# A change to a kernel

A Trainium2 kernel in Tile. Each change is traced through the code before it is run; then its result is given, and at the end why.

## The reference

~~~python
import math
import jax, jax.numpy as jnp
from jax import lax
import numpy as np
D_MODEL = 1024
BATCH = 1
SEQ = 512
DEPTH = 2
N_A = DEPTH // 2
N_B = DEPTH - N_A
Q_BLOCK = 128
RMS_EPS = 1e-6
FOX_HEADS = 16
FOX_HEAD_DIM = D_MODEL // FOX_HEADS
FOX_WIDTH = FOX_HEADS * FOX_HEAD_DIM
MLA_HEADS = 16
MLA_NOPE = 64
MLA_ROPE = 32
MLA_V = 64
KV_RANK = 4 * MLA_V
Q_RANK = 12 * MLA_V
ROPE_THETA = 10000.0
D_FF = ((8 * D_MODEL // 3 + 255) // 256) * 256
kernel_name = "yoco_fox_mla_hybrid"
def rmsnorm(x, g):
    xf = x.astype(jnp.float32)
    inv = lax.rsqrt(jnp.mean(xf * xf, axis=-1, keepdims=True) + RMS_EPS)
    return (xf * inv).astype(x.dtype) * g
def rope(x, positions):
    d = x.shape[-1]
    inv_freq = ROPE_THETA ** (-jnp.arange(0, d // 2, dtype=jnp.float32) * 2.0 / d)
    ang = positions.astype(jnp.float32)[..., None] * inv_freq
    cos = jnp.cos(ang)[:, :, None, :]
    sin = jnp.sin(ang)[:, :, None, :]
    xf = x.astype(jnp.float32)
    x1, x2 = xf[..., : d // 2], xf[..., d // 2:]
    out = jnp.concatenate([x1 * cos - x2 * sin, x1 * sin + x2 * cos], axis=-1)
    return out.astype(x.dtype)
def causal_block_attention(q, k, v, scale, log_f_cum=None):
    B, S, H, dq = q.shape
    nb = S // Q_BLOCK
    qb = q.reshape(B, nb, Q_BLOCK, H, dq).transpose(1, 0, 2, 3, 4)
    k_pos = jnp.arange(S)
    if log_f_cum is not None:
        cq_blocks = log_f_cum.reshape(B, nb, Q_BLOCK, H).transpose(1, 0, 2, 3)
        ck = log_f_cum.transpose(0, 2, 1)
    else:
        cq_blocks, ck = None, None
    def one_block(args):
        i, q_blk, cq = args
        s = jnp.einsum('bqhd,bkhd->bhqk', q_blk, k,
                       preferred_element_type=jnp.float32) * scale
        if cq is not None:
            s = s + (cq.transpose(0, 2, 1)[..., None] - ck[:, :, None, :])
        q_pos = i * Q_BLOCK + jnp.arange(Q_BLOCK)
        mask = k_pos[None, :] <= q_pos[:, None]
        s = jnp.where(mask[None, None], s, -jnp.inf)
        p = jax.nn.softmax(s, axis=-1)
        return jnp.einsum('bhqk,bkhd->bqhd', p.astype(v.dtype), v)
    out = lax.map(one_block, (jnp.arange(nb), qb, cq_blocks))
    return out.transpose(1, 0, 2, 3, 4).reshape(B, S, H, v.shape[-1])
def fox_attention(xn, w_in, b_f, w_o):
    B, S, _ = xn.shape
    proj = xn @ w_in
    q = proj[..., :FOX_WIDTH].reshape(B, S, FOX_HEADS, FOX_HEAD_DIM)
    k = proj[..., FOX_WIDTH:2 * FOX_WIDTH].reshape(B, S, FOX_HEADS, FOX_HEAD_DIM)
    v = proj[..., 2 * FOX_WIDTH:3 * FOX_WIDTH].reshape(B, S, FOX_HEADS, FOX_HEAD_DIM)
    f_logit = proj[..., 3 * FOX_WIDTH:] + b_f
    log_f = jax.nn.log_sigmoid(f_logit.astype(jnp.float32))
    cum = jnp.cumsum(log_f, axis=1)
    o = causal_block_attention(q, k, v, 1.0 / math.sqrt(FOX_HEAD_DIM), cum)
    return o.reshape(B, S, FOX_WIDTH) @ w_o
def mla_shared_kv(h, positions, kv_norm, w_kv_a, ckv_norm, w_uk, w_uv):
    B, S, _ = h.shape
    hn = rmsnorm(h, kv_norm)
    a = hn @ w_kv_a
    c_kv = rmsnorm(a[..., :KV_RANK], ckv_norm)
    k_rope = rope(a[..., KV_RANK:][:, :, None, :], positions)
    k_nope = jnp.einsum('bsr,rhd->bshd', c_kv, w_uk)
    v = jnp.einsum('bsr,rhd->bshd', c_kv, w_uv)
    k = jnp.concatenate(
        [k_nope, jnp.broadcast_to(k_rope, (B, S, MLA_HEADS, MLA_ROPE))], axis=-1)
    return k, v
def mla_attention(xn, positions, k, v, w_dq, cq_norm, w_uq, w_o):
    B, S, _ = xn.shape
    c_q = rmsnorm(xn @ w_dq, cq_norm)
    q = (c_q @ w_uq).reshape(B, S, MLA_HEADS, MLA_NOPE + MLA_ROPE)
    q = jnp.concatenate([q[..., :MLA_NOPE], rope(q[..., MLA_NOPE:], positions)], axis=-1)
    o = causal_block_attention(q, k, v, 1.0 / math.sqrt(MLA_NOPE + MLA_ROPE))
    return o.reshape(B, S, MLA_HEADS * MLA_V) @ w_o
def swiglu(xn, w_gate, w_up, w_down):
    return (jax.nn.silu(xn @ w_gate) * (xn @ w_up)) @ w_down
def setup_inputs(seed: int = 0) -> dict:
    key = jax.random.key(seed)
    ks = jax.random.split(key, 24)
    def nrm(k, shape, fan_in):
        return jax.random.normal(k, shape, jnp.float32) * (fan_in ** -0.5)
    def gain(k, shape):
        return 1.0 + 0.02 * jax.random.normal(k, shape, jnp.float32)
    x = jax.random.normal(ks[0], (BATCH, SEQ, D_MODEL), jnp.float32)
    positions = jnp.broadcast_to(jnp.arange(SEQ, dtype=jnp.int32), (BATCH, SEQ))
    return {
        "x": x,
        "positions": positions,
        "attn_norm": gain(ks[1], (DEPTH, D_MODEL)),
        "ffn_norm": gain(ks[2], (DEPTH, D_MODEL)),
        "w_gate": nrm(ks[3], (DEPTH, D_MODEL, D_FF), D_MODEL),
        "w_up": nrm(ks[4], (DEPTH, D_MODEL, D_FF), D_MODEL),
        "w_down": nrm(ks[5], (DEPTH, D_FF, D_MODEL), D_FF),
        "fox_w_in": nrm(ks[6], (N_A, D_MODEL, 3 * FOX_WIDTH + FOX_HEADS), D_MODEL),
        "fox_b_f": 3.0 + 0.5 * jax.random.normal(ks[7], (N_A, FOX_HEADS), jnp.float32),
        "fox_w_o": nrm(ks[8], (N_A, FOX_WIDTH, D_MODEL), FOX_WIDTH),
        "kv_norm": gain(ks[9], (D_MODEL,)),
        "w_kv_a": nrm(ks[10], (D_MODEL, KV_RANK + MLA_ROPE), D_MODEL),
        "ckv_norm": gain(ks[11], (KV_RANK,)),
        "w_uk": nrm(ks[12], (KV_RANK, MLA_HEADS, MLA_NOPE), KV_RANK),
        "w_uv": nrm(ks[13], (KV_RANK, MLA_HEADS, MLA_V), KV_RANK),
        "mla_w_dq": nrm(ks[14], (N_B, D_MODEL, Q_RANK), D_MODEL),
        "cq_norm": gain(ks[15], (N_B, Q_RANK)),
        "mla_w_uq": nrm(ks[16], (N_B, Q_RANK, MLA_HEADS * (MLA_NOPE + MLA_ROPE)), Q_RANK),
        "mla_w_o": nrm(ks[17], (N_B, MLA_HEADS * MLA_V, D_MODEL), MLA_HEADS * MLA_V),
        "final_norm": gain(ks[18], (D_MODEL,)),
    }
def reference(x, positions, attn_norm, ffn_norm, w_gate, w_up, w_down,
              fox_w_in, fox_b_f, fox_w_o, kv_norm, w_kv_a, ckv_norm, w_uk, w_uv,
              mla_w_dq, cq_norm, mla_w_uq, mla_w_o, final_norm):
    h = x
    k_shared, v_shared = None, None
    for l in range(DEPTH):
        if l == N_A:
            k_shared, v_shared = mla_shared_kv(h, positions, kv_norm, w_kv_a,
                                               ckv_norm, w_uk, w_uv)
        xn = rmsnorm(h, attn_norm[l])
        if l < N_A:
            h = h + fox_attention(xn, fox_w_in[l], fox_b_f[l], fox_w_o[l])
        else:
            j = l - N_A
            h = h + mla_attention(xn, positions, k_shared, v_shared,
                                  mla_w_dq[j], cq_norm[j], mla_w_uq[j], mla_w_o[j])
        h = h + swiglu(rmsnorm(h, ffn_norm[l]), w_gate[l], w_up[l], w_down[l])
    return rmsnorm(h, final_norm)
_drawn_inputs = setup_inputs
def setup_inputs(seed=0):
    import zlib
    import numpy as np
    out = dict(_drawn_inputs(seed))
    spreads = {}
    factors = {'attn_norm': 4.637,
     'ffn_norm': 2.735,
     'kv_norm': 8.0,
     'ckv_norm': 8.0,
     'cq_norm': 8.0,
     'final_norm': 2.908}
    for name, (base, spread) in spreads.items():
        noise = np.random.default_rng([zlib.crc32(name.encode()), seed]).standard_normal(out[name].shape)
        drawn = base * np.exp(spread * noise) if base else spread * noise
        out[name] = __import__('jax').numpy.asarray(drawn.astype(out[name].dtype))
    for name, factor in factors.items():
        out[name] = (out[name] * factor).astype(out[name].dtype)
    return out
~~~

## The kernel

This version passes the check below. Parts that the changes do not touch are left out, as marked.

~~~python
import math
from contextlib import ExitStack
import concourse.bass as bass
import concourse.tile as tile
from concourse import mybir
from concourse.masks import make_identity
from concourse._compat import with_exitstack
F32 = mybir.dt.float32
F32R = mybir.dt.float32r
BF16 = mybir.dt.bfloat16
I32 = mybir.dt.int32
AF = mybir.ActivationFunctionType
ALU = mybir.AluOpType
AX = mybir.AxisListType
P = 128
S = 512
NB = S // P
D = 1024
KT = D // P
FF = 2816
FT = FF // P
H = 16
NPAIR = H // 2
HD = 64
FOXW = H * HD
NOPE = 64
ROPE = 32
QW = NOPE + ROPE
KVR = 256
QR = 768
QT = QR // P
EPS = 1e-6
BIG = 1e30
CH = 1152
RND = 1.5 * 2.0 ** 23
TWO_PI = 2.0 * math.pi
def _two_pi_parts():
    import numpy as np
    parts, rest = [], TWO_PI
    for _ in range(3):
        m, e = math.frexp(rest)
        p = math.floor(math.ldexp(m, 12)) * math.ldexp(1.0, e - 12)
        parts.append(float(np.float32(p)))
        rest -= p
    parts.append(float(np.float32(rest)))
    return parts
# ... lines 47 to 55 left out
):
    nc = tc.nc
    PE, ACT, DVE, POOL, SP = nc.tensor, nc.scalar, nc.vector, nc.gpsimd, nc.sync
    const = ctx.enter_context(tc.tile_pool(name="const", bufs=1))
    wp = ctx.enter_context(tc.tile_pool(name="wp", bufs=3))
    big = ctx.enter_context(tc.tile_pool(name="big", bufs=2))
    tmp = ctx.enter_context(tc.tile_pool(name="tmp", bufs=4))
    small = ctx.enter_context(tc.tile_pool(name="small", bufs=8))
    PS = bass.MemoryType.PSUM
    ps_mm = ctx.enter_context(tc.tile_pool(name="ps_mm", bufs=2, space=PS))
    ps_s = ctx.enter_context(tc.tile_pool(name="ps_s", bufs=3, space=PS))
    ps_t = ctx.enter_context(tc.tile_pool(name="ps_t", bufs=2, space=PS))
    ps_o = ctx.enter_context(tc.tile_pool(name="ps_o", bufs=1, space=PS))
    def bank(pool, name):
        return pool.tile([P, 512], F32, name=name, tag="bank")
    dense_i = [0]
    def dense_bank():
        dense_i[0] += 1
        return bank(ps_mm if dense_i[0] % 5 < 2 else ps_s, "dn")
    def tmp_tile(name):
        return tmp.tile([P, 512], F32, name=name, tag="tmp")
    def kslice(w, c0, c1, k0=0, k1=None):
        v = w.rearrange("(k p) c -> p k c", p=P)
        return v[:, k0:(v.shape[1] if k1 is None else k1), c0:c1]
    def plain(n, shared=False):
        def f(stage, hi, lo):
            for a in range(0, n, 512):
                b = min(a + 512, n)
                ACT.copy(out=hi[:, a:b], in_=stage[:, a:b])
                (POOL if shared and a else DVE).tensor_tensor(
                    out=lo[:, a:b], in0=stage[:, a:b], in1=hi.bitcast(F32)[:, a:b], op=ALU.subtract)
        return f
    def gained(nk, nc_, gcol):
        def f(stage, hi, lo):
            for k in range(nk):
                sl = slice(k * nc_, (k + 1) * nc_)
                ACT.activation(out=hi[:, sl], in_=stage[:, sl], func=AF.Copy, scale=gcol(k))
                DVE.scalar_tensor_tensor(out=lo[:, sl], in0=stage[:, sl], scalar=gcol(k),
                                         in1=hi.bitcast(F32)[:, sl], op0=ALU.mult, op1=ALU.subtract)
        return f
# ... lines 96 to 99 left out
    def spec(key, dmas, split):
        specs.append((key, dmas, split))
    def _dma(i):
        st = wp.tile([P, CH], F32, name="wstage", tag="ws", bufs=2)
# ... lines 104 to 114 left out
    def _split(i):
        hi = wp.tile([P, CH], F32R, name="whi", tag="wh")
        lo = wp.tile([P, CH], F32R, name="wlo", tag="wl")
        specs[i][2](stages.pop(i), hi, lo)
        splits[i] = (hi, lo)
    def advance(i):
        while ctr["dma"] < min(i + 3, len(specs)):
            while ctr["split"] < ctr["dma"] - 1:
                _split(ctr["split"])
                ctr["split"] += 1
            _dma(ctr["dma"])
            ctr["dma"] += 1
        while ctr["split"] < min(i + 2, len(specs)):
            _split(ctr["split"])
            ctr["split"] += 1
    def getw(key):
        i = ctr["get"]
        assert specs[i][0] == key, (specs[i][0], key)
        advance(i)
        ctr["get"] += 1
        return splits.pop(i)
    FOX_PAIRS = [6, 7, 0, 1, 2, 3, 4, 5]
    FOX_QUADS = [3, 0, 1, 2]
    def spec_cols(key, w, c0, n=P, nk=KT, gain=None, shared=False):
        spec(key, [(0, (nk, n), kslice(w, c0, c0 + n))],
             plain(nk * n, shared) if gain is None else gained(nk, n, gain))
    w_in = fox_w_in[0]
    def spec_fox_qk(pp):
        spec_cols(("q", pp), w_in, pp * P, shared=True)
        spec_cols(("k", pp), w_in, FOXW + pp * P, shared=True)
    def spec_fox_v(qd):
        n = 272 if qd == 3 else 256
        for hf in range(2):
            c0 = 2 * FOXW + qd * 256
            spec(("v", qd, hf), [(0, (4, n), kslice(w_in, c0, c0 + n, 4 * hf, 4 * hf + 4))],
                 plain(4 * n, qd != 3))
# ... lines 151 to 161 left out
    def spec_ffn_up(l):
        for m in range(FT):
            spec_cols(("g", l, m), w_gate[l], m * P)
            spec_cols(("u", l, m), w_up[l], m * P)
    DK = [(0, 8), (8, 15), (15, 22)]
# ... lines 167 to 171 left out
    gain_t = const.tile([P, P], F32, name="gain_t")
    def gcol(base):
        return lambda k: gain_t[:, base + k:base + k + 1]
    G_ATTN, G_FFN, G_KV, G_CKV, G_CQ = 0, 16, 32, 40, 42
    for hf in range(2):
        spec(("kva", hf), [(0, (4, KVR + ROPE), kslice(w_kv_a, 0, KVR + ROPE, 4 * hf, 4 * hf + 4))],
             gained(4, KVR + ROPE, gcol(G_KV + 4 * hf)))
    for m in range(QT):
        spec_cols(("dq", m), mla_w_dq[0], m * P, gain=gcol(G_ATTN + 8))
    uk_f = w_uk.rearrange("r h d -> r (h d)")
    uv_f = w_uv.rearrange("r h d -> r (h d)")
    def spec_uk(pp):
        spec_cols(("uk", pp), uk_f, pp * P, nk=2)
    def spec_uv(qd):
        spec_cols(("uv", qd), uv_f, qd * 256, n=256, nk=2)
    def spec_uq(qd):
        def f(stage, hi, lo):
            s4 = stage.rearrange("p (k h c) -> p k h c", k=3, h=4)
            hf = hi.bitcast(F32)
            for c0, n in ((0, NOPE), (NOPE, ROPE)):
                off = 4 * c0
                sel = lambda t: t.rearrange("p (k c) -> p k c", k=3)[:, :, off:off + 4 * n].rearrange(
                    "p k (h c) -> p k h c", h=4)
                src = s4[:, :, :, c0:c0 + n]
                for k in range(3):
                    ACT.copy(out=sel(hi)[:, k], in_=src[:, k])
                    DVE.tensor_tensor(out=sel(lo)[:, k], in0=src[:, k], in1=sel(hf)[:, k], op=ALU.subtract)
        for hf_ in range(2):
            spec(("uq", qd, hf_), [(0, (3, 4 * QW), kslice(mla_w_uq[0], qd * 4 * QW, (qd + 1) * 4 * QW,
                                                          3 * hf_, 3 * hf_ + 3))], f)
    spec_uk(0)
    spec_uq(0)
    spec_uv(0)
    for i in range(NPAIR):
        qd = i // 2
        if i % 2 == 0:
            spec_uk(i + 1)
            if qd < 3:
                spec_uq(qd + 1)
        elif qd < 3:
            spec_uk(i + 1)
            spec_uv(qd + 1)
    for m in range(KT):
        spec_cols(("mwo", m), mla_w_o[0], m * P)
    spec_ffn_up(1)
    for hf in range(2):
        for k in range(0, FT, 2):
            spec(("d1", hf, k), [(0, (2, 512), kslice(w_down[1], hf * 512, hf * 512 + 512, k, k + 2))], plain(1024))
    ident = const.tile([P, P], F32, name="ident")
    make_identity(nc, ident)
    grow = tmp_tile("grow")
    POOL.memset(grow[:, 0:P], 0.0)
    def load_gains(base, src):
        ACT.dma_start(out=grow[base:base + src.shape[0], 0:P], in_=src)
    warm = tmp.tile([P, S], BF16, name="warm", tag="tmp")
    DVE.memset(warm, 0.0)
    idle = small.tile([P, 1], F32, name="idle", tag="idle", bufs=1)
    POOL.memset(idle, 0.0)
    def preload(func, after):
        ACT.activation(out=idle, in_=after, func=func, scale=0.0)
    preload(AF.Exp, idle)
    def gain_columns(lo, hi):
        pg = bank(ps_o, "pg")
        if lo == G_ATTN:
            for _ in range(9):
                PE.matmul(pg, lhsT=warm[:, 0:P], rhs=warm, start=True, stop=True)
        PE.transpose(pg[:, 0:P], grow[:, 0:P], ident)
        DVE.tensor_copy(out=gain_t[:, lo:hi], in_=pg[:, lo:hi])
    SP.dma_start(out=grow[0:16, 0:P], in_=attn_norm.rearrange("l (k p) -> (l k) p", p=P))
    xtok = big.tile([P, NB, D], F32, name="xtok", tag="big")
    xv = x[0].rearrange("(b p) d -> p b d", p=P)
    for c in range(4):
        SP.dma_start(out=xtok[:, :, c * 256:(c + 1) * 256], in_=xv[:, :, c * 256:(c + 1) * 256])
        if c == 1:
            _dma(0)
            ctr["dma"] = 1
    _dma(1)
    ctr["dma"] = 2
    gain_columns(G_ATTN, G_FFN)
    mask = const.tile([P, S], F32, name="mask")
    POOL.memset(mask, 0.0)
    POOL.affine_select(out=mask[:, S - P:S], in_=mask[:, S - P:S], pattern=[[-1, P]], compare_op=ALU.is_ge, fill=BIG,
                       base=0, channel_multiplier=1)
    ones = const.tile([P, 1], F32, name="ones")
    POOL.memset(ones, 1.0)
    h_all = const.tile([P, KT, S], F32, name="h_all")
    hT = [h_all[:, k, :] for k in range(KT)]
    class Rms:
        def __init__(self, n, width, eps=EPS):
            self.n, self.width, self.eps, self.i = n, width, eps, 0
            self.acc = tmp_tile("acc")
        def add(self, src):
            if self.i == 0:
                ACT.activation(out=self.acc, in_=src, func=AF.Square)
            else:
                sq = tmp_tile("sq")
                ACT.activation(out=sq, in_=src, func=AF.Square)
                (DVE if self.i == self.n - 1 else POOL).tensor_tensor(out=self.acc, in0=self.acc, in1=sq, op=ALU.add)
            self.i += 1
        def finish(self):
            ss = bank(ps_o, "ss")
            for b in range(NB):
                PE.matmul(ss[:, b:b + 1], lhsT=self.acc[:, b * P:(b + 1) * P], rhs=ones,
                          start=(b == 0), stop=(b == NB - 1))
            return rsqrt_col(ss[:, 0:NB], self.width)
    def rsqrt_col(ssum, width):
        v = small.tile([P, NB], F32, name="ms", tag="ms", bufs=2)
        y = small.tile([P, NB], F32, name="inv_col", tag="icol", bufs=4)
        t = small.tile([P, NB], F32, name="nt", tag="nt", bufs=2)
        DVE.tensor_scalar(out=v, in0=ssum, scalar1=1.0 / width, scalar2=EPS, op0=ALU.mult, op1=ALU.add)
        DVE.tensor_scalar(out=y.bitcast(I32), in0=v.bitcast(I32), scalar1=-0.5, scalar2=float(0x5F3759DF),
                          op0=ALU.mult, op1=ALU.add)
        DVE.tensor_scalar(out=v, in0=v, scalar1=-0.5, scalar2=None, op0=ALU.mult)
        for _ in range(3):
            DVE.tensor_tensor(out=t, in0=y, in1=y, op=ALU.mult)
            DVE.tensor_tensor(out=t, in0=t, in1=v, op=ALU.mult)
            DVE.scalar_tensor_tensor(out=y, in0=t, scalar=1.5, in1=y, op0=ALU.add, op1=ALU.mult)
        return y
    def to_row(col, scale=1.0):
        yb = tmp_tile("yb").rearrange("p (b c) -> p b c", b=NB)
        DVE.tensor_copy(out=yb, in_=col.rearrange("p (b o) -> p b o", o=1).broadcast_to([P, NB, P]))
        pr = bank(ps_o, "pr")
        for b in range(NB):
            PE.transpose(pr[:, b * P:(b + 1) * P], yb[:, b, :], ident)
        row = const.tile([P, S], F32, name="inv_row", tag="inv_row", bufs=2)
        ACT.activation(out=row, in_=pr, func=AF.Copy, scale=scale)
        return row
    def mm3(o, wh, wl, xh, xl, start, stop):
        PE.matmul(o, lhsT=wh, rhs=xh, start=start, stop=False)
        PE.matmul(o, lhsT=wh, rhs=xl, start=False, stop=False)
        PE.matmul(o, lhsT=wl, rhs=xh, start=False, stop=stop)
    def kview(t, n=P):
        return t.rearrange("p (k c) -> p k c", c=n) if t.shape[1] % n == 0 else \
            t[:, :(t.shape[1] // n) * n].rearrange("p (k c) -> p k c", c=n)
    def dense(o, wt, xs, ks, first, last):
        wh, wl = kview(wt[0]), kview(wt[1])
        for i, k in enumerate(ks):
            mm3(o, wh[:, k, :], wl[:, k, :], xs[:, 0, k, :], xs[:, 1, k, :],
                first and i == 0, last and i == len(ks) - 1)
    def gained_split(dst, k, src, g):
        if g is None:
            ACT.copy(out=dst[:, 0, k, :], in_=src)
            DVE.tensor_tensor(out=dst[:, 1, k, :], in0=src, in1=dst.bitcast(F32)[:, 0, k, :], op=ALU.subtract)
        else:
            ACT.activation(out=dst[:, 0, k, :], in_=src, func=AF.Copy, scale=g)
            DVE.scalar_tensor_tensor(out=dst[:, 1, k, :], in0=src, scalar=g, in1=dst.bitcast(F32)[:, 0, k, :],
                                     op0=ALU.mult, op1=ALU.subtract)
    def new_xs(name):
        return big.tile([P, 2, KT, S], F32R, name=name, tag="big")
    PT_A = [(0, 0), (0, 1), (0, 2), (0, 3)]
    PT_B = [(1, 1), (1, 2), (1, 3)]
    PT_C = [(3, 3), (2, 2), (2, 3)]
    PV_BLK = [(0, 4, 0), (1, 8, 1), (2, 2, 2), (3, 0, 2)]
    POFF = [0, 128, 384, 768]
    T_FIRST = ((PT_A, 4), (PT_B, 8))
    T_LAST = ((PT_C, 1),)
    class Attn:
        def __init__(self, pool):
            self.pool = pool
            self.pt = [pool.tile([P, 11 * P], F32R, name=f"pt{i}") for i in range(2)]
            for t in self.pt:
                POOL.memset(t.bitcast(F32)[:, 0:P], 0.0)
        def scores(self, passes):
            sA, sB, sC = (bank(ps_s, "s") for _ in range(3))
            self.views = []
            for qb, (t, off, n) in enumerate(((sA, 0, 256), (sA, 256, 256), (sB, 0, 384), (sC, 0, 512))):
                for i, (a, b) in enumerate(passes):
                    PE.matmul(t[:, off:off + n], lhsT=a[:, qb * P:(qb + 1) * P], rhs=b[:, 0:n],
                              start=(i == 0), stop=(i == len(passes) - 1))
                self.views.append(t[:, off:off + (qb + 1) * P])
        def softmax(self):
            self.p = self.pool.tile([P, 10 * P], F32, name="p", tag="p", bufs=1)
            ssum = small.tile([P, NB], F32, name="ssum", tag="ssum", bufs=2)
            nm = small.tile([P, NB], F32, name="nm", tag="nm", bufs=2)
            rs = small.tile([P, NB], F32, name="rs", tag="rs", bufs=2)
            for qb in (0, 2, 3, 1):
                n = (qb + 1) * P
                pv = self.p[:, POFF[qb]:POFF[qb] + n]
                sv = self.views[qb]
                DVE.tensor_tensor_reduce(out=sv, in0=sv, in1=mask[:, S - n:S], scale=1.0, scalar=BIG,
                                         op0=ALU.add, op1=ALU.min, accum_out=nm[:, qb:qb + 1])
                ACT.activation(out=pv, in_=sv, func=AF.Exp, bias=nm[:, qb:qb + 1], scale=-1.0,
                               accum_out=ssum[:, qb:qb + 1])
                DVE.reciprocal(out=rs[:, qb:qb + 1], in_=ssum[:, qb:qb + 1])
                r = rs[:, qb:qb + 1]
                cut = P if qb >= 2 else n
                POOL.tensor_scalar(out=pv[:, :cut], in0=pv[:, :cut], scalar1=r, scalar2=1.0,
                                   op0=ALU.mult, op1=ALU.mult)
                if cut < n:
                    DVE.tensor_scalar(out=pv[:, cut:], in0=pv[:, cut:], scalar1=r, scalar2=None, op0=ALU.mult)
        def transposes(self, which):
            for blks, c0 in which:
                t = bank(ps_o if blks is PT_C else ps_t, "t")
                for i, (kb, qb) in enumerate(blks):
                    PE.transpose(t[:, i * P:(i + 1) * P],
                                 self.p[:, POFF[qb] + kb * P:POFF[qb] + (kb + 1) * P], ident)
                n = len(blks) * P
                sl = slice(c0 * P, c0 * P + n)
                ACT.copy(out=self.pt[0][:, sl], in_=t[:, :n])
                DVE.tensor_tensor(out=self.pt[1][:, sl], in0=t[:, :n], in1=self.pt[0].bitcast(F32)[:, sl],
                                  op=ALU.subtract)
        def values(self, v, oraw, hb):
            o = bank(ps_o, "o")
            mms = [(kb, blk, q0, part) for kb, blk, q0 in PV_BLK for part in range(2)]
            for i, (kb, blk, q0, part) in enumerate(mms):
                n = S - q0 * P
                PE.matmul(o[:, q0 * P:S], lhsT=v(kb), rhs=self.pt[part][:, blk * P:blk * P + n],
                          start=(i == 0), stop=(i == len(mms) - 1))
            ot = tmp_tile("ot")
            ACT.copy(out=ot[0:64], in_=o[64:128])
            DVE.tensor_tensor(out=oraw[hb * 64:hb * 64 + 64], in0=o[0:64], in1=ot[0:64], op=ALU.add)
    def distribute(fills, steps, at):
        share = sum(c for c, _ in steps) / len(at)
        done = 0.0
        for c, f in steps:
            fills.setdefault(at[min(int((done + 0.5 * c) / share), len(at) - 1)], []).append(f)
            done += c
    def attention(att, order, passes, v, oT, fills):
        n_heads = 2 * len(order)
        att.scores(passes(0))
        att.softmax()
        for f in fills.get(-1, []):
            f()
        for n in range(n_heads):
            p, hb = divmod(n, 2)
            more = n + 1 < n_heads
            att.transposes(T_FIRST)
            if more:
                att.scores(passes(n + 1))
            att.transposes(T_LAST)
            if more:
                att.softmax()
            for f in fills.get(n, []):
                f()
            if hb == 0:
                oraw = tmp_tile("oraw")
            att.values(v(n), oraw, hb)
            if hb == 1:
                pp = order[p]
                ACT.copy(out=oT[:, 0, pp, :], in_=oraw)
                (POOL if more else DVE).tensor_tensor(
                    out=oT[:, 1, pp, :], in0=oraw, in1=oT.bitcast(F32)[:, 0, pp, :], op=ALU.subtract)
        for f in fills.get(n_heads, []):
            f()
    def v_unit(key, src, nk, halves, V, new_v, col, extra=None):
        steps = []
        st = {}
        n = 272 if extra else 256
        def go(hf, ks, b):
            if "w" not in st or st["hf"] != hf:
                st["w"] = getw(key(hf))
                st["hf"] = hf
                if not V:
                    V.extend(new_v())
            if hf == 0 and extra:
                st[b] = (dense_bank(), 0)
            elif hf == 0:
                st[b] = (st[b - 1][0] if b % 2 else bank(ps_mm, "vv"), (b % 2) * 256)
            wh = st["w"][0][:, :len(ks) * n].rearrange("p (k c) -> p k c", c=n)
            wl = st["w"][1][:, :len(ks) * n].rearrange("p (k c) -> p k c", c=n)
            t, off = st[b]
            first = hf == 0 and off == 0
            last = hf == halves - 1 and (extra or off == 256)
            for i, k in enumerate(ks):
                xh = src[:, 0, k, b * P:(b + 1) * P]
                xl = src[:, 1, k, b * P:(b + 1) * P]
                f, l = i == 0, i == len(ks) - 1
                PE.matmul(t[:, off:off + n], lhsT=xh, rhs=wh[:, i, :], start=first and f, stop=False)
                PE.matmul(t[:, off:off + n], lhsT=xh, rhs=wl[:, i, :], start=False, stop=False)
                PE.matmul(t[:, off:off + n], lhsT=xl, rhs=wh[:, i, :], start=False, stop=bool(last and l))
            if hf == halves - 1 and (extra or off == 256):
                for bb in ([b] if extra else [b - 1, b]):
                    tt, oo = st[bb]
                    for pr in range(2):
                        pv = tt[:, oo + pr * P:oo + (pr + 1) * P].rearrange("p (h d) -> p h d", h=2)
                        if col is None:
                            ACT.copy(out=V[pr][:, bb, :, 0:64], in_=pv)
                            DVE.tensor_tensor(out=V[pr][:, bb, :, 64:128], in0=pv,
                                              in1=V[pr].bitcast(F32)[:, bb, :, 0:64], op=ALU.subtract)
                        else:
                            c = col[:, bb:bb + 1]
                            ACT.activation(out=V[pr][:, bb, :, 0:64], in_=pv, func=AF.Copy, scale=c)
                            DVE.scalar_tensor_tensor(out=V[pr][:, bb, :, 64:128], in0=pv, scalar=c,
                                                     in1=V[pr].bitcast(F32)[:, bb, :, 0:64],
                                                     op0=ALU.mult, op1=ALU.subtract)
                    if extra:
                        extra(bb, tt[:, 256:272])
        per = nk // halves
        for hf in range(halves):
            for b in range(NB):
                ks = list(range(hf * per, (hf + 1) * per))
                steps.append((per * 3 * 0.109, lambda hf=hf, ks=ks, b=b: go(hf, ks, b)))
        return steps
    xs = new_xs("xs_fox")
    ssx = small.tile([P, NB, 2], F32, name="ssx", tag="ssx", bufs=1)
    xps = [ps_t, ps_t, ps_s, ps_s, ps_s, ps_o, ps_mm, ps_t]
    xbanks = []
    def keep(k):
        if k in (1, 2, 3, 4):
            DVE.tensor_copy(out=hT[k], in_=xbanks[k])
        else:
            ACT.copy(out=hT[k], in_=xbanks[k])
    def square(b):
        for hf in range(2):
            v = xtok[:, b, hf * 512:(hf + 1) * 512]
            jk = tmp_tile("junk")
            if b < 1:
                POOL.tensor_tensor(out=jk, in0=v, in1=v, op=ALU.mult)
                DVE.tensor_reduce(out=ssx[:, b, hf:hf + 1], in_=jk, axis=AX.X, op=ALU.add)
            else:
                ACT.activation(out=jk, in_=v, func=AF.Square, accum_out=ssx[:, b, hf:hf + 1])
    ET = mybir.EngineType
    with tc.manual_schedule(engines={ET.Activation, ET.DVE}):
        for k in range(KT):
            t = bank(xps[k], "xt")
            for b in range(NB):
                PE.transpose(t[:, b * P:(b + 1) * P], xtok[:, b, k * P:(k + 1) * P], ident)
            ACT.activation(out=xs[:, 0, k, :], in_=t, func=AF.Copy, scale=gcol(G_ATTN)(k))
            DVE.scalar_tensor_tensor(out=xs[:, 1, k, :], in0=t, scalar=gcol(G_ATTN)(k),
                                     in1=xs.bitcast(F32)[:, 0, k, :], op0=ALU.mult, op1=ALU.subtract)
            xbanks.append(t)
            if k == 2:
                advance(-1)
            if k == 4:
                keep(0)
        advance(0)
        for k in (6, 2, 3, 4, 5, 1, 7):
            keep(k)
        for b in range(NB):
            square(b)
        sx = small.tile([P, NB], F32, name="sx", tag="ssum", bufs=2)
        DVE.tensor_tensor(out=sx, in0=ssx[:, :, 0], in1=ssx[:, :, 1], op=ALU.add)
        icol = rsqrt_col(sx, D)
        irow = to_row(icol)
    with ExitStack() as fx:
        fpool = fx.enter_context(tc.tile_pool(name="fox", bufs=1))
        qk = [fpool.tile([P, 4, S], F32R, name=f"qk{i}") for i in range(3)]
        for t in qk:
            POOL.memset(t.bitcast(F32)[64:128, 2:4, :], 0.0)
            POOL.memset(t.bitcast(F32)[64:68, 2:4, :], 1.0)
        load_gains(G_FFN, ffn_norm.rearrange("l (k p) -> (l k) p", p=P))
        load_gains(G_KV, kv_norm.rearrange("(k p) -> k p", p=P))
        load_gains(G_CKV, ckv_norm.rearrange("(k p) -> k p", p=P))
        load_gains(G_CQ, cq_norm[0].rearrange("(k p) -> k p", p=P))
        gain_columns(G_FFN, G_CQ + QT)
        irow8 = fpool.tile([P, S], F32, name="irow8")
        POOL.tensor_scalar(out=irow8, in0=irow, scalar1=-HD ** -0.5, scalar2=1.0, op0=ALU.mult, op1=ALU.mult)
        bfr = fpool.tile([P, H], F32, name="bfr")
        ACT.dma_start(out=bfr, in_=fox_b_f.broadcast_to([P, H]))
        fl = fpool.tile([P, NB, H], F32, name="fl")
        frows = fpool.tile([P, S], F32R, name="frows")
        att = Attn(fpool)
        def vtiles():
            return [fpool.tile([P, NB, 2, P], F32R, name="v", tag="v", bufs=4) for _ in range(2)]
        def decay_rows(dst, head):
            fr = frows.bitcast(F32)
            SP.dma_start(out=dst[66:68, 2, :], in_=fr[head:head + 33:32, :])
            SP.dma_start(out=dst[64:66, 3, :], in_=fr[64 + head:64 + head + 33:32, :])
        def qk_units(pp, seq):
            steps = []
            for w, key in enumerate(("q", "k")):
                st = {}
                for c in range(4):
                    def go(c=c, w=w, key=key, st=st):
                        if c == 0:
                            st["w"] = getw((key, pp))
                            st["o"] = bank(ps_mm, "qkp")
                        dense(st["o"], st["w"], xs, [2 * c, 2 * c + 1], c == 0, c == 3)
                        if c == 3:
                            f = tmp_tile("qf")
                            DVE.tensor_tensor(out=f, in0=st["o"], in1=irow8 if w == 0 else irow, op=ALU.mult)
                            hl = fpool.tile([P, 2, S], F32R, name="hl", tag="hl", bufs=2)
                            ACT.copy(out=hl[:, 0, :], in_=f)
                            DVE.tensor_tensor(out=hl[:, 1, :], in0=f, in1=hl.bitcast(F32)[:, 0, :], op=ALU.subtract)
                            hf = hl.bitcast(F32)
                            for hb in range(2):
                                head = 2 * pp + hb
                                dst = qk[(2 * seq + hb) % 3].bitcast(F32)
                                r = slice(hb * 64, hb * 64 + 64)
                                if w == 0:
                                    SP.dma_start(out=dst[0:64, 0:3:2, :], in_=hf[r, 0:1, :].broadcast_to([64, 2, S]))
                                    SP.dma_start(out=dst[64:128, 0, :], in_=hf[r, 1, :])
                                else:
                                    SP.dma_start(out=dst[0:64, 1:4:2, :], in_=hf[r, :, :])
                                    SP.dma_start(out=dst[64:128, 1, :], in_=hf[r, 0, :])
                                    if seq:
                                        decay_rows(dst, head)
                    steps.append((6 * 0.216, go))
            return steps
        def run(steps):
            for _, f in steps:
                f()
        def fextra(b, ps):
            DVE.scalar_tensor_tensor(out=fl[:, b, :], in0=ps, scalar=icol[:, b:b + 1], in1=bfr,
                                     op0=ALU.mult, op1=ALU.add)
        def forget_rows():
            n = NB * H
            f2 = fl.rearrange("p b h -> p (b h)")
            w = [fpool.tile([P, n], F32, name=f"fw{i}") for i in range(4)]
            a, e, s2, acc = w
            DVE.tensor_scalar(out=a, in0=f2, scalar1=-1.0, scalar2=None, op0=ALU.mult)
            DVE.tensor_tensor(out=a, in0=a, in1=f2, op=ALU.min)
            ACT.activation(out=e, in_=a, func=AF.Exp)
            DVE.tensor_scalar(out=a, in0=e, scalar1=2.0, scalar2=None, op0=ALU.add)
            DVE.reciprocal(out=a, in_=a)
            DVE.tensor_tensor(out=a, in0=a, in1=e, op=ALU.mult)
            DVE.tensor_tensor(out=s2, in0=a, in1=a, op=ALU.mult)
# ... lines 579 to 593 left out
            def cumulate():
                pc = bank(ps_o, "pc")
                for b in range(NB):
                    PE.matmul(pc[:, b * P:S], lhsT=lfp[:, b, :], rhs=tri[:, 0:S - b * P], start=(b == 0), stop=(b == NB - 1))
                fh = tmp.tile([P, S], F32R, name="fh", tag="tmp")
                ACT.copy(out=fh, in_=pc)
                DVE.tensor_tensor(out=frows, in0=pc, in1=fh.bitcast(F32), op=ALU.subtract)
                for r in (0, 64):
                    ACT.copy(out=frows[r:r + 32], in_=pc[r:r + 32])
# ... lines 603 to 617 left out
        def wo_step(m, ks, last):
            def go():
                if m not in wo_open:
                    wo_open[m] = getw(("fwo", m)), bank(ps_mm if m < 2 else ps_s, "wo"), 0
                w, o, done = wo_open[m]
                dense(o, w, oT, ks, done == 0, last)
                wo_open[m] = w, o, done + len(ks)
            return (len(ks) * 3 * 0.216, go)
        WO_K = FOX_PAIRS
        fills = {}
        for p in range(1, NPAIR):
            steps = qk_units(FOX_PAIRS[p], p)
            if p in (3, 5):
                qd = (p + 1) // 2
                steps += v_unit(lambda hf, q_=FOX_QUADS[qd]: ("v", q_, hf), xs, KT, 2, vts[qd], vtiles, icol)
            distribute(fills, steps, [-1, 0] if p == 1 else [2 * p - 3, 2 * p - 2])
        for m in range(2):
            for c in range(0, 6, 2):
                distribute(fills, [wo_step(m, WO_K[c:c + 2], False)], [13 if m == 0 else 14])
        for m, c0, c1, at in ((0, 6, 7, 15), (1, 6, 7, 15), (2, 0, 2, 15), (2, 2, 5, 16)):
            distribute(fills, [wo_step(m, WO_K[c0:c1], False)], [at])
        def fox_passes(n):
            t = qk[n % 3]
            return [(t[:, 0, :], t[:, 1, :]), (t[:, 2, :], t[:, 3, :])]
        attention(att, FOX_PAIRS, fox_passes,
                  lambda n: (lambda kb: vts[n // 4][n // 2 % 2][:, kb, n % 2, :]), oT, fills)
    def out_proj(prefix, oT, opened, ks, next_norm, gain, gamma_none=False):
        xs2 = new_xs("xs")
        rms = Rms(KT, D)
        for m in range(KT):
            if m in opened:
                w, o, done = opened[m]
                dense(o, w, oT, ks[done:], False, True)
            else:
                w, o = getw((prefix, m)), dense_bank()
                dense(o, w, oT, ks, True, True)
# ... lines 654 to 657 left out
    def ffn_in(l, xs2, rms, actA, actB, beside=None):
        def aview(m, part):
            return actA[:, part, m, :] if m < 8 else actB[:, part, m - 8, :]
        row = None
        for m in range(FT):
            wg = getw(("g", l, m))
            og = dense_bank()
            dense(og, wg, xs2, range(KT), True, True)
            if row is None:
                col = rms.finish()
            wu = getw(("u", l, m))
            ou = dense_bank()
            dense(ou, wu, xs2, range(KT), True, True)
            if row is None:
                row = to_row(col)
            g = tmp_tile("g")
# ... lines 674 to 681 left out
            DVE.tensor_tensor(out=lo, in0=u, in1=hi.bitcast(F32), op=ALU.subtract)
            if beside is not None:
                beside(m)
        return aview
    if dbg is not None and "x0" in dbg:
        for k in range(KT):
            SP.dma_start(out=dbg["x0"][k], in_=hT[k])
    xs, rms = out_proj("fwo", oT, wo_open, WO_K, None, gcol(G_FFN))
    if dbg is not None and "h_fox" in dbg:
        for k in range(KT):
            SP.dma_start(out=dbg["h_fox"][k], in_=hT[k])
    rope_c = const.tile([P, S], F32, name="rope_c")
    rope_s = const.tile([P, S], F32, name="rope_s")
    def rope_tables():
        pi_ = tmp.tile([P, S], I32, name="pi_", tag="tmp")
        ACT.dma_start(out=pi_, in_=positions.broadcast_to([P, S]))
        fr = small.tile([P, 1], F32, name="fr", tag="fr", bufs=1)
        ACT.dma_start(out=fr, in_=inv_freq)
        sg = small.tile([P, 1], F32, name="sg", tag="sg", bufs=1)
# ... lines 701 to 721 left out
    SWAP = [(i + 16) % 32 for i in range(32)]
    with ExitStack() as fx:
        actA = new_xs("actA0")
        ap = fx.enter_context(tc.tile_pool(name="act0", bufs=1))
        actB = ap.tile([P, 2, FT - 8, S], F32R, name="actB0")
# ... lines 727 to 730 left out
        for m in range(KT):
# ... lines 732 to 739 left out
            rms.add(hT[m])
    if dbg is not None and "h_ffn0" in dbg:
        for k in range(KT):
            SP.dma_start(out=dbg["h_ffn0"][k], in_=hT[k])
    with ExitStack() as fx:
        mp = fx.enter_context(tc.tile_pool(name="mla", bufs=1))
        qk = [mp.tile([P, 4, S], F32R, name=f"mqk{i}") for i in range(3)]
        kr = mp.tile([P, S], F32R, name="kr")
        att = Attn(mp)
        cc = big.tile([P, 2, KT, S], F32R, name="cc", tag="big")
        def mvt():
            return [mp.tile([P, NB, 2, P], F32R, name="mv", tag="mv", bufs=3) for _ in range(2)]
# ... lines 752 to 766 left out
        cf = mp.tile([P, 2, S], F32, name="ckv", tag="hl", bufs=3)
        ckv = cf.rearrange("p t (b c) -> p (t b) c", c=KVR)
        kro = tmp_tile("kro").rearrange("p (b c) -> p b c", b=NB)
        ssk = small.tile([P, NB], F32, name="ssk", tag="ssk", bufs=1)
# ... lines 771 to 781 left out
        def feature_major():
            t = bank(ps_o, "kt")
            for b in range(NB):
                PE.transpose(t[0:ROPE, b * P:(b + 1) * P], kro[:, b, 0:ROPE], ident)
            krf = tmp_tile("krf")
            ACT.copy(out=krf[0:ROPE], in_=t[0:ROPE])
            for m in range(2):
                t = bank(ps_t, "ct")
                for b in range(NB):
                    PE.transpose(t[:, b * P:(b + 1) * P], ckv[:, b, m * P:(m + 1) * P], ident)
                gained_split(cc, 6 + m, t, gcol(G_CKV)(m))
            rope_keys(krf)
        def rope_keys(krf):
# ... lines 795 to 800 left out
            krs = mp.tile([P, 2, S], F32R, name="krs", tag="rr", bufs=1)
# ... lines 802 to 818 left out
        state = {}
        early = [ps_mm, ps_s, ps_s, ps_o]
        def mbank(name):
            return bank(early.pop(0) if early else ps_mm, name)
        def k_unit(pp):
            def go():
# ... lines 825 to 829 left out
                hl = mp.tile([P, 2, S], F32R, name="hl", tag="hl", bufs=3)
# ... lines 831 to 838 left out
        def to_heads(pp):
            hl, rr = state[("q", pp)].bitcast(F32), state["rr"].bitcast(F32)
            for hb in range(2):
                dst = qk[(2 * pp + hb) % 3].bitcast(F32)
                j = (2 * pp + hb) % 4
                for q in range(2):
                    SP.dma_start(out=dst[q * 64:(q + 1) * 64, 3, :], in_=rr[j * ROPE:(j + 1) * ROPE])
                SP.dma_start(out=dst[:, 0, :], in_=hl[hb * 64:hb * 64 + 64])
# ... lines 847 to 863 left out
        def nope_unit(qd, t):
            pp = 2 * qd + t
            def done(o):
                f = tmp_tile("qf")
                DVE.tensor_tensor(out=f, in0=o, in1=state["qrow"], op=ALU.mult)
                hl = mp.tile([P, 2, S], F32R, name="hl", tag="hl", bufs=3)
                ACT.copy(out=hl[:, 0, :], in_=f)
                DVE.tensor_tensor(out=hl[:, 1, :], in0=f, in1=hl.bitcast(F32)[:, 0, :], op=ALU.subtract)
                state[("q", pp)] = hl
            return uq_unit(qd, t, done)
        def rope_unit(qd):
            def done(o):
                raw = tmp_tile("qr")
                ACT.copy(out=raw, in_=o)
                sw = tmp_tile("sw")
                DVE.stream_shuffle(sw, raw, SWAP)
                POOL.tensor_tensor(out=sw, in0=sw, in1=rope_s, op=ALU.mult)
                DVE.tensor_tensor(out=raw, in0=raw, in1=rope_c, op=ALU.mult)
                DVE.tensor_tensor(out=raw, in0=raw, in1=sw, op=ALU.add)
                rr = mp.tile([P, 2, S], F32R, name="rr", tag="rr", bufs=1)
                ACT.copy(out=rr[:, 0, :], in_=raw)
                DVE.tensor_tensor(out=rr[:, 1, :], in0=raw, in1=rr.bitcast(F32)[:, 0, :], op=ALU.subtract)
                state["rr"] = rr
            return uq_unit(qd, 2, done)
        def uv_unit(qd, V):
            return v_unit(lambda hf: ("uv", qd), cc[:, :, 6:8, :], 2, 1, V, mvt, None)
# ... lines 890 to 903 left out
        def wo2_step(m, ks):
            def go():
                if m not in wo_open2:
                    wo_open2[m] = getw(("mwo", m)), bank(ps_mm if m < 2 else ps_s, "wo"), 0
                w, o, done = wo_open2[m]
                dense(o, w, oT, ks, done == 0, False)
                wo_open2[m] = w, o, done + len(ks)
            return (len(ks) * 3 * 0.216, go)
        fills = {}
        steps_f = lambda steps: [f for _, f in steps]
        for p in range(1, NPAIR):
# ... lines 915 to 921 left out
            elif qd < 3:
                steps += nope_unit(qd, 1) + uv_unit(qd, vts[qd])
            else:
                nope, uv = nope_unit(qd, 1), uv_unit(qd, vts[qd])
                fills[9] = steps_f(steps + nope[:1])
                fills[10] = steps_f(nope[1:] + uv[:2])
                fills[11] = steps_f(uv[2:])
                continue
            distribute(fills, steps, [-1, 0] if p == 1 else [2 * p - 3, 2 * p - 2])
        for at, m, c0, c1 in ((12, 0, 0, 4), (13, 0, 4, 6), (13, 1, 0, 2), (14, 1, 2, 6), (15, 0, 6, 7), (15, 1, 6, 7),
                              (15, 2, 0, 2), (16, 2, 2, 5)):
            fills.setdefault(at, []).append(wo2_step(m, WO2[c0:c1])[1])
        def mla_passes(n):
            t = qk[n % 3]
            return [(t[:, 0, :], t[:, 1, :]), (t[:, 0, :], t[:, 2, :]), (t[:, 3, :], kr)]
        attention(att, list(range(NPAIR)), mla_passes,
                  lambda n: (lambda kb: vts[n // 4][n // 2 % 2][:, kb, n % 2, :]), oT, fills)
    xs, rms = out_proj("mwo", oT, wo_open2, WO2, None, gcol(G_FFN + 8))
    if dbg is not None and "h_mla" in dbg:
        for k in range(KT):
            SP.dma_start(out=dbg["h_mla"][k], in_=hT[k])
    with ExitStack() as fx:
        actA = new_xs("actA1")
        ap = fx.enter_context(tc.tile_pool(name="act1", bufs=1))
        actB = ap.tile([P, 2, FT - 8, S], F32R, name="actB1")
        def token_major(m):
            k = m - 4
            if k not in range(KT):
                return
            t = bank(ps_t, "ht")
            for b in range(NB):
                PE.transpose(t[:, b * P:(b + 1) * P], hT[k][:, b * P:(b + 1) * P], ident)
            ACT.copy(out=hT[k], in_=t)
        aview = ffn_in(1, xs, rms, actA, actB, token_major)
        fn = ap.tile([P, D], F32, name="fn")
        ACT.dma_start(out=fn, in_=final_norm.rearrange("(o d) -> o d", o=1).broadcast_to([P, D]))
        ssf = small.tile([P, NB, 2], F32, name="ssf", tag="ssx", bufs=1)
        root = small.tile([P, NB], F32, name="root", tag="root", bufs=1)
        rows = [h_all[:, hf * 4:hf * 4 + 4, :] for hf in range(2)]
        fnv = fn.rearrange("p (f a c) -> p f a c", f=2, a=4)
        for hf in range(2):
            banks = [dense_bank() for _ in range(NB)]
            J = 3
# ... lines 965 to 991 left out
            for b in range(NB if hf == 1 else 0):
                v = rows[hf][:, :, b * P:(b + 1) * P]
                r = root[:, b:b + 1]
                ms = small.tile([P, 1], F32, name="ms1", tag="ms1", bufs=2)
                t1 = small.tile([P, 1], F32, name="t1", tag="t1", bufs=2)
# ... lines 997 to 1010 left out
_INS = ['x', 'positions', 'attn_norm', 'ffn_norm', 'w_gate', 'w_up', 'w_down', 'fox_w_in', 'fox_b_f', 'fox_w_o',
        'kv_norm', 'w_kv_a', 'ckv_norm', 'w_uk', 'w_uv', 'mla_w_dq', 'cq_norm', 'mla_w_uq', 'mla_w_o', 'final_norm']
def _inv_freq():
    import numpy as np
    f = (10000.0 ** (-np.arange(16, dtype=np.float64) * 2.0 / 32.0)).astype(np.float32)
    return np.ascontiguousarray(np.tile(f, 8).reshape(P, 1))
def kernel(**inputs):
# ... lines 1018 to 1024 left out
    for name, a in host.items():
        arrays[f"in_{name}"] = a
        args.append(nc.dram_tensor(f"in_{name}", a.shape, mybir.dt.from_np(a.dtype), kind="ExternalInput").ap())
    args.append(nc.dram_tensor("out_0", (1, S, D), F32, kind="ExternalOutput").ap())
# ... lines 1029 to 1033 left out
~~~

## The check

Each version is built for the chip and then run in the instruction-level simulator with its race detector on. The run must end, and the outputs must be finite and agree with the reference within bounds. A version can fail by a data race, a semaphore race, a deadlock, NaN or inf, wrong values, a read of memory that it has not written, or a refusal by the build. The simulator fills memory that was never written with NaN and refuses most reads of bytes that still belong to an earlier tile. Tile gives a tile its slot at its first write; tiles of one tag take their slots in the order in which the code first writes them, while other ready work may be reordered; a deadlock over slots is found when the kernel is built. The race detector takes semaphore waits and drains, with what follows from them, as order. Queue order serves between TensorE's matmuls and transposes, except in the row-tile case below; on another engine it does not order a compute instruction's write after an earlier compute instruction's read, whatever the distance. It also counts as data races, when nothing orders them, two engines on one PSUM bank and 32-partition quadrant, reads included; two matmuls from different row tiles of one tiling mode into one bank and quadrant; and two Pool instructions in which different Q7 cores both read or both write the same 16 partitions, the cores being counted from each operand's start partition. A wait on an engine's compute instruction covers its earlier compute instructions. Most reads of SBUF or PSUM bytes last written under another tensor's name are refused, padding included.

## Change 1, to the kernel above

~~~diff
--- before.py
+++ after.py
@@ -344,7 +344,7 @@
             ssum = small.tile([P, NB], F32, name="ssum", tag="ssum", bufs=2)
             nm = small.tile([P, NB], F32, name="nm", tag="nm", bufs=2)
             rs = small.tile([P, NB], F32, name="rs", tag="rs", bufs=2)
-            for qb in (0, 2, 3, 1):
+            for qb in range(NB):
                 n = (qb + 1) * P
                 pv = self.p[:, POFF[qb]:POFF[qb] + n]
                 sv = self.views[qb]
@@ -395,12 +395,12 @@
         for n in range(n_heads):
             p, hb = divmod(n, 2)
             more = n + 1 < n_heads
+            if more:
+                att.scores(passes(n + 1))
             att.transposes(T_FIRST)
             if more:
-                att.scores(passes(n + 1))
+                att.softmax()
             att.transposes(T_LAST)
-            if more:
-                att.softmax()
             for f in fills.get(n, []):
                 f()
             if hb == 0:
~~~

### Trace

1. Hunks.
 - Hunk 1, `softmax`: the loop order `(0, 2, 3, 1)` becomes `range(NB)`, that is 0, 1, 2, 3. It touches `self.p` (tag "p", bufs=1), the score banks sA, sB, sC of `ps_s`, and columns of `nm`, `ssum`, `rs`.
 - Hunk 2, `attention`: `att.scores(passes(n + 1))` moves ahead of `att.transposes(T_FIRST)`. `att.softmax()` moves ahead of `att.transposes(T_LAST)`. It touches `ps_s` (3 slots), `ps_t` (2), `ps_o` (1), `self.views`, `self.p` and `self.pt`. Both attention layers call it.

2. Hunk 1: does any trip depend on an earlier one?
 - `POFF = [0, 128, 384, 768]` with widths 128, 256, 384, 512 gives disjoint ranges ending at 1280 = 10 * P, so all of `p` is written in either order.
 - Trips 0 and 1 share bank sA, at columns 0:128 and 256:512. The DVE reduce of trip 1 can meet the ACT Exp of trip 0 in that bank. The Trainium skill's PSUM page says that two engines on one bank and quadrant collide, even at disjoint columns.
 - Both accesses go through the same tile `sA`, and Tile serializes a same-bank pair of two engines within a tensor. The cost is waiting, not a race.
 - The order change alone leaves every value as it was.

3. Scores moved up: are the operands ready, and are the banks free?
 - `passes(n + 1)` reads `qk[(n + 1) % 3]`. Between the old and new positions stands only `transposes(T_FIRST)`, which does not touch `qk`.
 - The fills of trip n still come later, and those of trip n-1 still come earlier. For p = 2 the fills sit at trips 1 and 2 and write `qk[4 % 3]` and `qk[5 % 3]`. Trip 1 issues scores(2) on `qk[2]` before its fills, and trip 3 issues scores(4) after those of trip 2.
 - The three "s" banks of head n are last read by softmax n, which is written earlier in the code. Their release needs nothing from the moved transposes. No slot cycle appears here.

4. Softmax moved up: can the new `p` get its single slot?
 - `self.p = self.pool.tile([P, 10 * P], F32, name="p", tag="p", bufs=1)` makes a new tile, first written by the Exp of qb = 0.
 - The previous tile's accessors are its own softmax and the transposes issued through `self.p` before the rebinding. On trip 0 these are the seven blocks of `T_FIRST`.
 - PE runs scores(1), then those seven, and the release follows. The Exp waits on them, and nothing they wait on waits for the Exp. The slot wait is satisfiable.

5. Which tile does `T_LAST` read now?
 - The line is `self.p[:, POFF[qb] + kb * P:POFF[qb] + (kb + 1) * P]`, and `self.p` is looked up at the call.
 - Trip 0: softmax(0) before the loop bound p0. `T_FIRST` transposes p0 into pt blocks 4..7 and 8..10. `att.softmax()` then rebinds `self.p` to p1. `T_LAST` transposes (3,3), (2,2), (2,3) out of p1 into pt blocks 1..3.
 - Trip 7: `T_FIRST` reads p7 and `T_LAST` reads p8. Trip 14: p14 and p15.
 - Trip 15: `more` is false, so both read p15. Only the last head is whole.

6. Is that read caught as stale or unwritten?
 - The blocks read lie at columns 1152:1280, 640:768 and 1024:1152 of the new `p`. Softmax n+1 has written and scaled them all under that tile, and the data dependency makes PE wait for the Pool and DVE scaling. The read is of live, finite data.
 - Block 0 of `pt` still holds the zeros from the memset in `__init__`, which the (3, 0, 2) entry of `PV_BLK` needs.

7. Does the mixture reach the output?
 - `values` uses `(2, 2, 2)`, i.e. blocks 2 and 3 for kb = 2, and `(3, 0, 2)`, i.e. blocks 0 and 1 for kb = 3, with `v(n)` of head n.
 - Queries 256..511 of head n therefore get head n+1's weights on keys 256..383, and queries 384..511 also on keys 384..511. Those are the diagonal blocks and one beside them.
 - The rows mix two normalizations and need not sum to 1. This hits 15 of 16 heads in FoX and 15 of 16 in MLA, then passes through `oT` into `h`.
 - The heads have separate q, k and forget columns, so their weights differ by the order of the weights themselves.

8. Remaining places: the `ps_o` "t" bank of `T_LAST` is written before the fills and `values` of the same trip, as before. The `ps_t` banks still rotate over two slots.

9. Weighing: no race, slot cycle or unwritten read follows from the printed lines. The certain fault, on every schedule, is the rebinding of `self.p` before `T_LAST`. It yields finite, wrong attention for half the tokens in nearly every head. The forecast is that the run ends and the comparison with the reference fails.

Verdict before the run: it gives wrong values (chance of passing: 2 in 100).

### Result

The version gave wrong values.

~~~text
output 0 (1, 512, 1024): relative error 9.685e-01 (under 2e-2 is asked for); farthest at (0, 339, 894): 9.636552810668945 for -10.83786392211914
~~~

## Trying a fix

Step 5 found it: `att.softmax()` rebinds `self.p` before `att.transposes(T_LAST)`. The relative error 9.685e-01 fits step 7's mixed heads; token 339 lies in its queries 256..511. The repair must hand T_LAST the old tile; the single "p" slot can stay.

~~~diff
--- before.py
+++ after.py
@@ -360,10 +360,10 @@
                 if cut < n:
                     DVE.tensor_scalar(out=pv[:, cut:], in0=pv[:, cut:], scalar1=r, scalar2=None, op0=ALU.mult)
-        def transposes(self, which):
+        def transposes(self, which, probs):
             for blks, c0 in which:
                 t = bank(ps_o if blks is PT_C else ps_t, "t")
                 for i, (kb, qb) in enumerate(blks):
                     PE.transpose(t[:, i * P:(i + 1) * P],
-                                 self.p[:, POFF[qb] + kb * P:POFF[qb] + (kb + 1) * P], ident)
+                                 probs[:, POFF[qb] + kb * P:POFF[qb] + (kb + 1) * P], ident)
                 n = len(blks) * P
                 sl = slice(c0 * P, c0 * P + n)
@@ -398,8 +398,9 @@
             if more:
                 att.scores(passes(n + 1))
-            att.transposes(T_FIRST)
+            probs = att.p
+            att.transposes(T_FIRST, probs)
             if more:
                 att.softmax()
-            att.transposes(T_LAST)
+            att.transposes(T_LAST, probs)
             for f in fills.get(n, []):
                 f()
~~~

Both transpose calls now read head n's tile, while scores and softmax keep their new places. The new risk is the one slot of "p": the first Exp of head n+1 must wait for the T_LAST transposes, which come later in the code. Those need only head n's scaled `p` and a `ps_o` bank released by earlier work, so no cycle closes. No space is added. A slot deadlock remains the main, small doubt. Chance of passing: 87 in 100.

The patched version passed the check.

The run confirms that both transpose calls can read head n's tile with scores and softmax in their new places, and that the single "p" slot closes no cycle; the patched version was not run on a chip. The patch cures the fault and takes back no line of the change. The Exp of head n+1 still waits for `T_LAST`. `range(NB)` and the early scores passed together, neither tested alone.

## Why change 1 failed

The rule that decides is in the code: an emitted instruction names the tile that the Python attribute holds at the call, and Tile orders the instruction by the tile it names. Before the change, `att.softmax()` stood after `att.transposes(T_LAST)`, so all ten blocks were read before the rebinding. The failing program itself carries the wrong operand, so a chip would compute the same mixture (not run).

The trace in hindsight. The forecast was right. Step 5 decided it by asking which tile `self.p` names at each call; step 7 carried the mixture to the output. Recounted, the seven `T_FIRST` blocks, the three column ranges, the pt blocks 1..3 and queries 256..511 all hold.

One small slip in step 6: "PE wait for the Pool and DVE scaling". The Pool scales only `pv[:, :cut]` with `cut` = 128 for `qb >= 2`; all three blocks lie beyond it and are scaled by DVE alone. The outcome does not depend on it. The "forget columns" of step 7 exist in FoX alone; the MLA heads differ by their own q columns and the non-rope part of k.

The patched version keeps `range(NB)` and the early scores, which settles the doubts of steps 2 and 3 for the check. Step 4 found the slot wait satisfiable for the seven blocks of `T_FIRST`; in the patched version the old tile's release also waits for the three of `T_LAST`, and the passing build shows that this wait is met too. Step 5 rests on printed lines alone; the addition into `h` that step 7 names lies in left-out lines.

To carry over. When a change moves a call that rebinds an attribute such as `self.p` past a call that reads it, in either direction, list for each call, trip by trip, which tile the attribute names; Tile orders accesses to the named tile but cannot know that another head's tile was meant.
